# Rescheduling of the PE, ScalarE and VectorE streams: first norm statistics, recurrent output loop, and the tail of the attention block running into its output projection

A Trainium2 kernel in raw Bass, reviewed for correctness before it was run.

## The reference

~~~python
import math
import jax, jax.numpy as jnp
from jax import lax
import numpy as np
D_MODEL = 2048
BATCH = 1
SEQ = 256
DEPTH = 2
PLE_DIM = 256
D_A = D_MODEL // 2
A_GROUPS = 8
CONV_A_WIDTH = 31
D_B = D_MODEL // 2
RG_HEADS = 8
RG_HEAD_DIM = D_B // RG_HEADS
CONV_B_WIDTH = 4
RG_C = 8.0
SB_HEADS = 16
SB_HEAD_DIM = D_MODEL // SB_HEADS
BLOCK_Q = 128
D_FF = 4 * D_MODEL
N_EVEN = (DEPTH + 1) // 2
N_ODD = DEPTH // 2
EPS = 1e-6
D_IN_REC = 2 * D_A + 2 * D_B
kernel_name = "hybrid_conformer_rglru_stickbreaking_trunk"
def rms_norm(x, g):
    xf = x.astype(jnp.float32)
    y = xf * lax.rsqrt(jnp.mean(xf * xf, axis=-1, keepdims=True) + EPS)
    return (y * g.astype(jnp.float32)).astype(x.dtype)
def layer_norm(x, g, b):
    xf = x.astype(jnp.float32)
    mu = jnp.mean(xf, axis=-1, keepdims=True)
    var = jnp.mean(jnp.square(xf - mu), axis=-1, keepdims=True)
    y = (xf - mu) * lax.rsqrt(var + EPS)
    return (y * g.astype(jnp.float32) + b.astype(jnp.float32)).astype(x.dtype)
def causal_depthwise_conv(x, w, b):
    k_width = w.shape[0]
    out = lax.conv_general_dilated(
        x, w[:, None, :].astype(x.dtype), window_strides=(1,), padding=[(k_width - 1, 0)],
        dimension_numbers=("NWC", "WIO", "NWC"), feature_group_count=x.shape[-1])
    return out + b
def rg_lru(x, w_a, b_a, w_x, b_x, lam):
    bsz, seq, ch = x.shape
    xh = x.reshape(bsz, seq, RG_HEADS, RG_HEAD_DIM)
    r = jax.nn.sigmoid(jnp.einsum("bshi,hij->bshj", xh, w_a).reshape(bsz, seq, ch) + b_a)
    i = jax.nn.sigmoid(jnp.einsum("bshi,hij->bshj", xh, w_x).reshape(bsz, seq, ch) + b_x)
    log_a = -RG_C * r.astype(jnp.float32) * jax.nn.softplus(-lam.astype(jnp.float32))
    a = jnp.exp(log_a)
    mult = jnp.sqrt(-jnp.expm1(2.0 * log_a))
    u = mult * (i * x).astype(jnp.float32)
    def combine(c1, c2):
        a1, u1 = c1
        a2, u2 = c2
        return a1 * a2, a2 * u1 + u2
    _, h = lax.associative_scan(combine, (a, u), axis=1)
    return h.astype(x.dtype)
def conv_recurrent_mixer(hn, w_in, conv_a_w, conv_a_b, ln_a_g, ln_a_b,
                         conv_b_w, conv_b_b, w_rg_a, b_rg_a, w_rg_x, b_rg_x, rg_lambda, w_out):
    u = hn @ w_in
    a_val, a_gate, xr, gr = jnp.split(u, [D_A, 2 * D_A, 2 * D_A + D_B], axis=-1)
    ya = a_val * jax.nn.sigmoid(a_gate)
    ya = causal_depthwise_conv(ya, conv_a_w, conv_a_b)
    ya = jax.nn.silu(layer_norm(ya, ln_a_g, ln_a_b))
    xr = causal_depthwise_conv(xr, conv_b_w, conv_b_b)
    yb = rg_lru(xr, w_rg_a, b_rg_a, w_rg_x, b_rg_x, rg_lambda) * jax.nn.gelu(gr)
    return jnp.concatenate([ya, yb], axis=-1) @ w_out
def stick_breaking_attention(q, k, v):
    bsz, nh, seq, dh = q.shape
    n_blocks = seq // BLOCK_Q
    scale = 1.0 / math.sqrt(dh)
    q_blocks = q.reshape(bsz, nh, n_blocks, BLOCK_Q, dh).transpose(2, 0, 1, 3, 4)
    key_pos = jnp.arange(seq)
    def one_block(args):
        q_blk, blk_idx = args
        z = jnp.einsum("bhqd,bhkd->bhqk", q_blk, k,
                       preferred_element_type=jnp.float32) * scale
        q_pos = blk_idx * BLOCK_Q + jnp.arange(BLOCK_Q)
        mask = key_pos[None, :] < q_pos[:, None]
        log_one_minus = jnp.where(mask, -jax.nn.softplus(z), 0.0)
        key_axis = log_one_minus.ndim - 1
        tail = lax.cumsum(log_one_minus, axis=key_axis, reverse=True) - log_one_minus
        log_w = jax.nn.log_sigmoid(z) + tail
        w = jnp.where(mask, jnp.exp(log_w), 0.0)
        return jnp.einsum("bhqk,bhkd->bhqd", w.astype(v.dtype), v)
    out = lax.map(one_block, (q_blocks, jnp.arange(n_blocks)))
    return out.transpose(1, 2, 0, 3, 4).reshape(bsz, nh, seq, dh)
def stick_breaking_mixer(hn, w_qkv, w_o):
    bsz, seq, _ = hn.shape
    qkv = hn @ w_qkv
    q, k, v = jnp.split(qkv, 3, axis=-1)
    to_heads = lambda t: t.reshape(bsz, seq, SB_HEADS, SB_HEAD_DIM).transpose(0, 2, 1, 3)
    o = stick_breaking_attention(to_heads(q), to_heads(k), to_heads(v))
    o = o.transpose(0, 2, 1, 3).reshape(bsz, seq, D_MODEL)
    return o @ w_o
def squared_relu_mlp(hn, w_up, w_down):
    return jnp.square(jax.nn.relu(hn @ w_up)) @ w_down
def setup_inputs(seed: int = 0) -> dict:
    key = jax.random.key(seed)
    ks = jax.random.split(key, 32)
    f32 = jnp.float32
    nrm = lambda k, shape, fan_in: jax.random.normal(k, shape, f32) * (fan_in ** -0.5)
    gain = lambda k, shape: 1.0 + 0.05 * jax.random.normal(k, shape, f32)
    small = lambda k, shape: 0.02 * jax.random.normal(k, shape, f32)
    a_c = jax.random.uniform(ks[16], (N_EVEN, D_B), f32, 0.9, 0.999)
    a0 = a_c ** (1.0 / RG_C)
    rg_lambda = jnp.log(a0) - jnp.log1p(-a0)
    return {
        "x": jax.random.normal(ks[0], (BATCH, SEQ, D_MODEL), f32),
        "p": jax.random.normal(ks[1], (DEPTH, BATCH, SEQ, PLE_DIM), f32),
        "norm_mix_g": gain(ks[2], (DEPTH, D_MODEL)),
        "norm_mlp_g": gain(ks[3], (DEPTH, D_MODEL)),
        "norm_ple_g": gain(ks[4], (DEPTH, D_MODEL)),
        "norm_f_g": gain(ks[5], (D_MODEL,)),
        "w_in_rec": nrm(ks[6], (N_EVEN, D_MODEL, D_IN_REC), D_MODEL),
        "conv_a_w": nrm(ks[7], (N_EVEN, CONV_A_WIDTH, D_A), CONV_A_WIDTH),
        "conv_a_b": small(ks[8], (N_EVEN, D_A)),
        "ln_a_g": gain(ks[9], (N_EVEN, D_A)),
        "ln_a_b": small(ks[10], (N_EVEN, D_A)),
        "conv_b_w": nrm(ks[11], (N_EVEN, CONV_B_WIDTH, D_B), CONV_B_WIDTH),
        "conv_b_b": small(ks[12], (N_EVEN, D_B)),
        "w_rg_a": nrm(ks[13], (N_EVEN, RG_HEADS, RG_HEAD_DIM, RG_HEAD_DIM), RG_HEAD_DIM),
        "b_rg_a": small(ks[14], (N_EVEN, D_B)),
        "w_rg_x": nrm(ks[15], (N_EVEN, RG_HEADS, RG_HEAD_DIM, RG_HEAD_DIM), RG_HEAD_DIM),
        "b_rg_x": small(ks[17], (N_EVEN, D_B)),
        "rg_lambda": rg_lambda,
        "w_out_rec": nrm(ks[18], (N_EVEN, D_A + D_B, D_MODEL), D_A + D_B),
        "w_qkv": nrm(ks[19], (N_ODD, D_MODEL, 3 * D_MODEL), D_MODEL),
        "w_o_attn": nrm(ks[20], (N_ODD, D_MODEL, D_MODEL), D_MODEL),
        "w_mlp_up": nrm(ks[21], (DEPTH, D_MODEL, D_FF), D_MODEL),
        "w_mlp_down": nrm(ks[22], (DEPTH, D_FF, D_MODEL), D_FF),
        "w_ple_proj": nrm(ks[23], (DEPTH, PLE_DIM, D_MODEL), PLE_DIM),
        "w_ple_gate": nrm(ks[24], (DEPTH, D_MODEL, D_MODEL), D_MODEL),
    }
def reference(x, p, norm_mix_g, norm_mlp_g, norm_ple_g, norm_f_g, w_in_rec, conv_a_w, conv_a_b,
              ln_a_g, ln_a_b, conv_b_w, conv_b_b, w_rg_a, b_rg_a, w_rg_x, b_rg_x, rg_lambda,
              w_out_rec, w_qkv, w_o_attn, w_mlp_up, w_mlp_down, w_ple_proj, w_ple_gate):
    h = x
    for i in range(DEPTH):
        j = i // 2
        hn = rms_norm(h, norm_mix_g[i])
        if i % 2 == 0:
            mix = conv_recurrent_mixer(hn, w_in_rec[j], conv_a_w[j], conv_a_b[j], ln_a_g[j], ln_a_b[j],
                                       conv_b_w[j], conv_b_b[j], w_rg_a[j], b_rg_a[j], w_rg_x[j],
                                       b_rg_x[j], rg_lambda[j], w_out_rec[j])
        else:
            mix = stick_breaking_mixer(hn, w_qkv[j], w_o_attn[j])
        h = h + mix
        h = h + squared_relu_mlp(rms_norm(h, norm_mlp_g[i]), w_mlp_up[i], w_mlp_down[i])
        gate = jax.nn.sigmoid(rms_norm(h, norm_ple_g[i]) @ w_ple_gate[i])
        h = h + (p[i] @ w_ple_proj[i]) * gate
    return rms_norm(h, norm_f_g)
_drawn_inputs = setup_inputs
def setup_inputs(seed=0):
    import zlib
    import numpy as np
    out = dict(_drawn_inputs(seed))
    spreads = {}
    factors = {'norm_ple_g': 7.326, 'conv_a_b': 3.157, 'ln_a_b': 6.832, 'b_rg_a': 52.824, 'b_rg_x': 29.04}
    for name, (base, spread) in spreads.items():
        noise = np.random.default_rng([zlib.crc32(name.encode()), seed]).standard_normal(out[name].shape)
        drawn = base * np.exp(spread * noise) if base else spread * noise
        out[name] = __import__('jax').numpy.asarray(drawn.astype(out[name].dtype))
    for name, factor in factors.items():
        out[name] = (out[name] * factor).astype(out[name].dtype)
    return out
~~~

## The kernel before

This version passed the check below.

Parts that the change does not touch are left out, as marked.

~~~python
from contextlib import ExitStack
import concourse.bass as bass
from concourse import mybir
P = 128
D = 2048
T = 256
FF = 4 * D
PLE = 256
DA = D // 2
DB = D // 2
CA = 31
CB = 4
DH = 128
NT = D // P
NG = D // T
CHUNK = 1024
NRAW = 4
NSPL = 8
EPS = 1e-6
PAD_A = CA - 1
PAD_B = CB - 1
XRP = PAD_B + T + 1
ALU = mybir.AluOpType
ACT = mybir.ActivationFunctionType
F32 = mybir.dt.float32
F32R = mybir.dt.float32r
AX_X = mybir.AxisListType.X
G_REC, C_REC = 0, 2
C_RG = 8
G_GLU, C_GLU = 8, 34
G_OUTB, C_OUTB = 16, 66
G_PLE0, C_PLE0 = 24, 82
G_OUTA, C_OUTA = 32, 87
G_MLP0, C_MLP0 = 40, 103
G_GATE0, C_GATE0 = 104, 359
G_QKV, C_QKV = 112, 391
# ... lines 37 to 40 left out
CHUNKS = 812
H_OUTB, H_OUTA, H_MLP0, H_GATE0, H_OUT1, H_MLP1, H_GATE1 = 0, 8, 16, 48, 56, 64, 96
NDG = 14
CA_PE = 24
CSTEPS = 39
LAM_STEPS = 17
GAIN = 0
CONV_A_W = GAIN + 7 * NT
CONV_A_B = CONV_A_W + 8 * CA
LN_G = CONV_A_B + 8
LN_B = LN_G + 8
CONV_B_W = LN_B + 8
CONV_B_B = CONV_B_W + 8 * CB
RG_BA = CONV_B_B + 8
RG_BX = RG_BA + 8
LAMBDA = RG_BX + 8
NPAR = LAMBDA + 8
def trunk(nc, xT, pT, par, w_in, w_rg_a, w_rg_x, w_out, w_qkv, w_o, w_up, w_down, w_proj, w_gate, outT):
    with ExitStack() as ctx:
        def sb(name, shape, dt=F32):
            return ctx.enter_context(nc.sbuf_tensor(name, shape, dt))
        def sem(name):
            return ctx.enter_context(nc.semaphore(name))
# ... lines 64 to 81 left out
        XA = sb("XA", [P, NT, 2, T], F32R)
        with nc.sbuf_tensor("glu", [P, 8, PAD_A + T], F32) as glu, \
                nc.sbuf_tensor("xrp", [P, 2, XRP], F32) as xrp, \
                nc.sbuf_tensor("rest", [P, 8 * 2 * T - 8 * (PAD_A + T) - 2 * XRP], F32), \
                nc.sbuf_tensor("rg", [P, 8, 2, T], F32) as rg:
            pass
        XB = sb("XB", [P, NT, 2, T], F32R)
        with nc.sbuf_tensor("qk0", [P, 2, 2, 2, T], F32R) as qk0, nc.sbuf_tensor("v0", [P, 2, 2, T], F32R) as v0, \
                nc.sbuf_tensor("te", [P, 2, 384], F32) as te:
            pass
        pp = sb("pp", [P, NT, T])
        with nc.sbuf_tensor("wrg", [P, 2, 4, 2, 256], F32R) as wrg:
            pass
        with nc.sbuf_tensor("mlt", [P, 8, T], F32) as mlt, nc.sbuf_tensor("dec", [P, 8, T], F32) as dec:
            pass
        with nc.sbuf_tensor("y", [P, 8, T], F32) as y, nc.sbuf_tensor("y2", [P, T], F32) as y2, \
                nc.sbuf_tensor("dg", [P, NDG, P], F32) as dg, nc.sbuf_tensor("ident", [P, P], F32) as ident:
# ... lines 99 to 104 left out
        ps = ctx.enter_context(nc.psum_tensor("ps", [P, 4, 512], F32))
        Z = ctx.enter_context(nc.psum_tensor("Z", [P, 2, 512], F32))
        O = ctx.enter_context(nc.psum_tensor("O", [P, 2, 512], F32))
# ... lines 108 to 193 left out
        def _(sp):
# ... lines 195 to 212 left out
            def mlp(layer, m):
                def up(f, i):
                    for s in range(2):
                        load_group(m + 4 * s, f * 8 + i, w_up[layer], f * D + i * 512 + 256 * s)
                def down(f):
                    with sp.Fori(0, 4) as i:
                        for s in range(2):
# ... lines 220 to 224 left out
                with sp.Fori(1, 4) as f:
                    with sp.Fori(0, 4) as i:
                        up(f, i)
                    down(f)
            def square(m, w):
                load_pair(m, w, (0, 256))
                with sp.Fori(1, 4) as i:
# ... lines 232 to 290 left out
        def _(pool):
# ... lines 292 to 297 left out
            pool.memset(tl[:, 0, 0:P], -1.0)
            pool.memset(tl[:, 1, 0:P], 1.0).then_inc(consts_ready, 1)
            pool.wait_ge(consts_ready, 1)
            pool.affine_select(out=tl[:, 0, P:2 * P], in_=tl[:, 0, 0:P], compare_op=ALU.is_ge, fill=0.0, base=0,
# ... lines 302 to 307 left out
        def _(pe):
            def chunk(b, m, it, x, kt0, first, last, tokens_out=False, releases=1):
                pe.wait_ge(lo_ready, it * 8 + (m + 1))
                w = spl[:, m % NSPL, :, :, :]
                for q in range(4):
                    kt, start, stop = kt0 + q, first and q == 0, last and q == 3
                    for o in range(2):
# ... lines 315 to 318 left out
                        else:
                            pe.matmul(ps[:, b + o, :], w[:, q, 0, c], x[:, kt, :, :], start=start, stop=False)
                            mm = pe.matmul(ps[:, b + o, 0:256], w[:, q, 1, c], x[:, kt, 0, :], start=False, stop=stop)
                mm.then_inc(chunk_used, releases)
            def gemm(g, gi, m, it, x, tiles=None, rows=(0, 4, 8, 12), tokens_out=False, mid=None):
                if counts(g - 1, gi):
                    pe.wait_ge(sum_ready, gi + (g - 1))
                for j, row in enumerate(rows):
                    if mid is not None and j == len(rows) // 2:
                        mid()
                    if tiles is not None:
                        pe.wait_ge(*tiles[j])
                    chunk(2 * (g % 2), m + j, it, x, row, j == 0, j == len(rows) - 1, tokens_out)
            def first_pair(g, m, x, tiles, stat=None, releases=1):
                for j in range(4):
                    pe.wait_ge(*tiles[j])
                    for s in range(2):
                        if j == 0 and g + s > 1:
                            pe.wait_ge(sum_ready, g + s - 1)
                        if j == 3 and s == 1 and stat is not None:
                            stat()
                        chunk(2 * s, m + 2 * j + s, 0, x, 4 * j, j == 0, j == 3,
                              releases=releases if j == 3 and s == 1 else 1)
            def stats(n, columns=False):
                pe.wait_ge(sq_folded, 16 * (n + 1))
                if n > 0:
                    pe.wait_ge(rstd_ready, n)
                mm = pe.matmul(Z[:, 0, 0:256], onesD[:, :], nacc[:, :], start=True, stop=True)
                if columns:
                    for t in range(2):
                        mm = pe.matmul(Z[:, 0, 256 + t:257 + t], nacc[:, t * P:(t + 1) * P], onesD[:, 0:1],
                                       start=False, stop=True, skip_group_check=True)
                mm.then_inc(stat_ready, 1)
            def after_res(f):
                return [(res_tiles, f + 2 * j + 2) for j in range(4)]
            def ple(g, m, layer, units):
                for u in units:
                    c, b = m + 1 + u // 2, 2 * (u % 2)
# ... lines 357 to 368 left out
            def scores(pr, i, s):
                pe.wait_ge(qk_split, i * 6 + (3 * pr + 2))
                if counts(pr, i):
                    pe.wait_ge(logw_cut, i * 2 + pr)
                q, k = qk[s][:, 0, :, :, :], qk[s][:, 1, :, :, :]
                for e in range(2):
# ... lines 375 to 380 left out
            def suffix_sums(pr, i):
# ... lines 382 to 388 left out
                mm.then_inc(logw_ready, 1)
            def values(pr, i, s):
                v = vv[s]
                pe.wait_ge(qk_split, i * 6 + (3 * pr + 3))
                pe.wait_ge(w_split, i * 2 + (pr + 1))
                if counts(pr, i):
                    pe.wait_ge(att_tiles, i * 2 + pr)
                for e in range(2):
                    hc = slice(e * P, (e + 1) * P)
# ... lines 398 to 411 left out
                             [(up_tiles, u + 2 * j + 2) for j in range(4)])
                with pe.Fori(1, 4) as f:
                    with pe.Fori(0, 4) as i:
                        for s in range(2):
                            gemm(g + s, f * 16 + i * 2, m + 4 * s, f * 8 + i, x)
                    with pe.Fori(0, 4) as i:
                        for s in range(2):
                            gemm(g + 8 + s, f * 16 + i * 2, m + 32 + 4 * s, f * 8 + i, hid,
                                 [(up_tiles, f * 8 + (u + 2 * j + 2)) for j in range(4)])
            def square(g, m, x, tiles):
                first_pair(g, m, x, tiles)
                with pe.Fori(1, 4) as i:
                    for s in range(2):
                        gemm(g + s, i * 2, m + 4 * s, i, x, tiles)
            def after_norm(g, m, x, f_in, norm):
                first_pair(g, m, x, after_res(f_in), lambda: stats(norm))
                with pe.Fori(1, 4) as i:
                    for s in range(2):
                        gemm(g + s, i * 2, m + 4 * s, i, x)
            pe.wait_ge(consts_ready, 1)
            first_pair(G_REC, 0, XA, after_res(0), lambda: stats(0), releases=3)
            def rg_head(pair, j):
                B = (Z, O)[j]
                if j == 0:
                    pe.wait_ge(xr_tiles, pair + 1)
                if pair > 0:
                    pe.wait_ge(rg_sum, 2 * pair + j - 1)
                for a in range(2):
                    x, w = XB[:, 8 + 2 * pair + j, :, :], wrg[:, a, pair, :, j * P:(j + 1) * P]
                    pe.matmul(B[:, a, :], w[:, 0, :], x, start=True, stop=False)
                    mm = pe.matmul(B[:, a, 0:256], w[:, 1, :], x[:, 0, :], start=False, stop=True)
                mm.then_inc(rg_done, 1)
            pe.wait_ge(lo_ready, C_RG + 2)
            for i in range(1, 4):
                for s in range(2):
                    gemm(G_REC + 2 * i + s, 0, C_REC + 8 * i + 4 * s, 0, XA)
                    rg_head(i - 1, s)
            rg_head(3, 0)
            rg_head(3, 1)
            def conv(pair, count, tap, n):
                if tap == 0:
                    pe.wait_ge(glu_ready, pair + 1)
                for k in range(tap, tap + n):
                    pe.wait_ge(dg_ready, count + (k + 1))
                    pe.matmul(O[:, 0, 0:256], dg[:, k % NDG, :], glu[:, bass.ds(pair * 2 + 1, 1), k:k + T],
                              start=(k == 0), stop=(k == CA_PE - 1), skip_group_check=True).then_inc(dg_used, 1)
            gemm(G_GLU, 0, C_GLU, 0, XA)
            pe.wait_ge(rg_sum, 8)
# ... lines 460 to 466 left out
            def ln_mean(n):
                pe.wait_ge(ln_part, n)
                pe.matmul(Z[:, 0, 0:256], onesA[:, :], nacc[:, :], start=True, stop=True).then_inc(ln_stat, 1)
            for s in range(NG):
                gemm(G_OUTB + s, 0, C_OUTB + 2 * s, 0, XB, [(yb_tiles, 1)] * 2, (8, 12),
# ... lines 472 to 480 left out
            def pair(s, i, first):
                g, m = G_QKV + 3 * s, C_QKV + 12 * s
                if first:
                    first_pair(g, m, XB, after_res(24), lambda: stats(3, columns=True))
                else:
                    gemm(g, i * 6, m, i * 3, XB)
                    gemm(g + 1, i * 6, m + 4, i * 3, XB, mid=lambda: suffix_sums(s - 1, i))
                gemm(g + 2, i * 6, m + 8, i * 3, XB, tokens_out=True,
                     mid=None if first else lambda: values(s - 1, i, (s - 1) % 2))
                scores(s, i, s)
            pair(0, 0, True)
            pair(1, 0, False)
            with pe.Fori(1, 4) as i:
                pair(0, i, False)
                pair(1, i, False)
            ple(G_PLE1, C_PLE1, 1, range(4))
            suffix_sums(7, 0)
            ple(G_PLE1, C_PLE1, 1, range(4, 8))
            values(7, 0, 1)
            square(G_OUT1, C_OUT1, XA, [(att_tiles, 2 * j + 2) for j in range(4)])
            mlp(G_MLP1, C_MLP1, XB, XA, 32, 4, 32)
            after_norm(G_GATE1, C_GATE1, XB, 40, 5)
            stats(6)
        @block.scalar
        def _(act):
            def copy(out, in_, scale=1.0):
                return act.activation(out, in_, ACT.Copy, scale=scale)
            def split(m, it=0):
                if m < CHUNKS:
# ... lines 510 to 512 left out
                    copy(spl[:, m % NSPL, :, 0, :], raw[:, m % NRAW, :, :]).then_inc(hi_ready, 1)
            def period(m, it, k=4):
                for q in range(k):
                    split(m + NSPL + q, it)
            def split_rg(j):
                m = C_RG + j
                act.wait_ge(raw_landed[m % NRAW], 16 * (m // NRAW + 1))
                copy(wrg[:, j, :, 0, :], raw[:, m % NRAW, :, :]).then_inc(hi_ready, 1)
            def take_cross(g, gi, ready):
                if counts(g, gi):
                    act.wait_ge(sum_ready, gi + g)
                act.wait_ge(*ready)
                b = 2 * (g % 2)
                copy(cross[:, :, :], ps[:, b:b + 2, 256:512]).then_inc(cross_copied, 1)
            def group_done(m, it):
                return chunk_used, it * 8 + (m + 4)
            def group(g, gi, m, it, first=False, later=0):
                if not first:
                    period(m, it, 4 - later)
                    take_cross(g, gi, group_done(m, it))
                else:
                    s, m = g % 2, m - 4 * (g % 2)
                    for q in range(7 * s, 7 + s):
                        split(m + NSPL + q)
                    take_cross(g, 0, (chunk_used, m + 7 + s))
            def norm(n, columns=False):
                act.wait_ge(stat_ready, n + 1)
                r = act.activation(rB[:, :], Z[:, 0, 0:256], ACT.Sqrt, bias=epsb[:, :])
                if columns:
                    r = act.activation(rC[:, :], Z[:, 0, 256:258], ACT.Sqrt, bias=epsb[:, :])
                r.then_inc(root_ready, 1)
            def squares(t0):
                act.activation(tv[:, :, :], h[:, bass.ds(t0, 2), :], ACT.Square).then_inc(sq_ready, 1)
            def res_his(t0, n, X):
                for j in range(2):
                    r = act.activation(X[:, bass.ds(t0 + j, 1), 0, :], h[:, bass.ds(t0 + j, 1), :], ACT.Identity,
                                       scale=gain(n, t0 + j))
                r.then_inc(res_hi, 1)
            def residual(hidx, t0, n, X):
                act.wait_ge(res_ready, hidx + 1)
                squares(t0)
                if X is not None:
                    res_his(t0, n, X)
                else:
# ... lines 557 to 560 left out
                    r.then_inc(out_scaled, 1)
            def up(g, gi, m, it, u, t0, hid, norm_n=None, first=False):
                group(g, gi, m, it, first)
                if norm_n is not None:
# ... lines 565 to 568 left out
                copy(hid[:, bass.ds(t0, 2), 0, :], tv[:, :, :]).then_inc(up_hi, 1)
            def gate(g, gi, m, it, k, hidx, t0, n, X, norm_n=None, first=False):
                group(g, gi, m, it, first, 2)
                if norm_n is not None:
                    norm(norm_n)
                if not first:
                    split(m + 2 + NSPL, it)
                act.wait_ge(gate_scaled, k + 1)
                act.activation(tv[:, :, :], tv[:, :, :], ACT.Sigmoid).then_inc(gate_sig, 1)
                if not first:
                    split(m + 3 + NSPL, it)
                residual(hidx, t0, n, X)
            def out_groups(g, m, hidx, n, X, first=False):
                if first:
                    for s in range(2):
                        group(g + s, 0, m + 4 * s, 0, True)
                        residual(hidx + s, 2 * s, n, X)
                with act.Fori(1 if first else 0, 4) as i:
                    for s in range(2):
                        group(g + s, i * 2, m + 4 * s, i, later=1)
                        split(m + 4 * s + 3 + NSPL, i)
                        residual(i * 2 + (hidx + s), i * 4 + 2 * s, n, X)
            def mlp(g, m, u, hidx, norm_in, hid, n, X):
                for s in range(2):
                    up(g + s, 0, m + 4 * s, 0, u + s, 2 * s, hid, norm_in if s == 0 else None, True)
                with act.Fori(1, 4) as i:
                    for s in range(2):
# ... lines 596 to 637 left out
            act.wait_ge(lam_abs, 1)
            act.activation(small[:, 1, :], small[:, 0, :], ACT.Exp, scale=-1.0).then_inc(lam_exp, 1)
            for f in range(3, 8):
                square_x(f)
# ... lines 642 to 645 left out
            def round_x(c):
                act.wait_ge(xr_step, c * 9 + 9)
                copy(XB[:, bass.ds(c * 2 + 8, 2), 0, :], pp[:, bass.ds(c * 2, 2), :]).then_inc(xr_hi, 1)
            def gelu_gate(c):
                act.wait_ge(gr_scaled, c + 1)
# ... lines 651 to 731 left out
            def glu_pair(c):
                for q in range(8):
                    tap_matrices(c - 1, c * CA_PE - CA_PE, 3 * q, 3)
                    split(C_GLU + NSPL + q, c)
                    if isinstance(c, int) and q == 4:
                        act.wait_ge(rg_vec, 6)
                        copy(XB[:, 8:16, 0, :], pp[:, 0:8, :]).then_inc(rg_act, 1)
                    if q % 4 == 3:
                        take_cross(G_GLU + q // 4, c * 2, group_done(C_GLU + q - 3, c))
# ... lines 741 to 743 left out
            with act.Fori(2, 4) as c:
                glu_pair(c)
            def ple_cross(g, m, layer, units):
                for u in units:
                    take_cross(g + u, 0, (ple_done, 7 * layer + u + 1) if u < 7 else (chunk_used, m + 5))
# ... lines 749 to 760 left out
            for k in range(2):
                act.wait_ge(ln_vec, 3 + k)
                for t in range(4 * k, 4 * k + 4):
                    r = act.activation(y[:, t, :], y[:, t, :], ACT.Silu, scale=par_col(LN_G + t), bias=par_col(LN_B + t))
                    if t == 4 * k + 1:
                        ple_cross(G_PLE0, C_PLE0, 0, (1 + 3 * k,))
                r.then_inc(ln_act, 1)
                ple_cross(G_PLE0, C_PLE0, 0, (2 + 3 * k,))
                act.wait_ge(ln_act, 3 + 2 * k)
                copy(XB[:, 4 * k:4 * k + 4, 0, :], y[:, 4 * k:4 * k + 4, :]).then_inc(ln_act, 1)
                ple_cross(G_PLE0, C_PLE0, 0, (3 + 3 * k,))
            ple_cross(G_PLE0, C_PLE0, 0, (7,))
            period(C_PLE0, 0, 5)
            with act.Fori(0, 2) as i:
                for s in range(4):
                    m = C_OUTA + 2 * s
                    take_cross(G_OUTA + s, i * 4, (chunk_used, i * 8 + (m + 2)))
                    split(m + NSPL, i)
                    act.wait_ge(res_ready, i * 4 + (H_OUTA + s + 1))
                    squares(i * 8 + 2 * s)
                    split(m + NSPL + 1, i)
                    res_his(i * 8 + 2 * s, 1, XA)
            mlp(G_MLP0, C_MLP0, 0, H_MLP0, 1, XB, 2, XA)
            gates(G_GATE0, C_GATE0, 0, H_GATE0, 2, 3, XB)
            def soft_exp(pr, i):
                act.wait_ge(z_ready, i * 2 + (pr + 1))
                act.activation(te[:, :, :], Z[:, :, 0:384], ACT.Abs).then_inc(z_abs, 1)
                act.wait_ge(z_abs, i * 2 + (pr + 1))
                act.activation(te[:, :, :], te[:, :, :], ACT.Exp, scale=-1.0).then_inc(z_exp, 1)
                act.wait_ge(z_exp, i * 2 + (pr + 1))
                act.activation(te[:, :, :], te[:, :, :], ACT.Ln, bias=1.0).then_inc(z_log, 1)
            def soft_round(pr, i):
                act.wait_ge(soft_ready, i * 2 + (pr + 1))
                copy(ws[:, :, 0, :], tl[:, :, :]).then_inc(soft_hi, 1)
            def weights_exp(pr, i):
                act.wait_ge(logw_cut, i * 2 + (pr + 1))
                act.activation(tl[:, :, :], te[:, :, :], ACT.Exp).then_inc(w_exp, 1)
            def weights_round(pr, i):
                act.wait_ge(w_ready, i * 2 + (pr + 1))
                copy(ws[:, :, 0, :], tl[:, :, :]).then_inc(w_hi, 1)
            def out_round(pr, i):
                act.wait_ge(o_ready, i * 2 + (pr + 1))
                copy(XA[:, bass.ds(i * 4 + 2 * pr, 2), 0, :], O[:, :, 0:256]).then_inc(o_hi, 1)
            def qkv(part, s, i, first=False):
                g, m = G_QKV + 3 * s + part, C_QKV + 12 * s + 4 * part
                steps = ((soft_exp, soft_round, None, None), (None, None, weights_exp, weights_round),
                         (None, None, None, out_round))[part]
                if first and part < 2:
                    group(g, 0, m, 0, True)
                else:
                    for q in range(4):
# ... lines 812 to 814 left out
                if not (first and part < 2):
                    take_cross(g, i * 6, group_done(m, i * 3))
                if first and part == 0:
                    norm(3, columns=True)
                act.wait_ge(qk_scaled, i * 6 + (3 * s + part + 1))
                out = vv[s][:, :, 0, :] if part == 2 else qk[s][:, part, :, 0, :]
                copy(out, tv[:, :, :]).then_inc(qk_hi, 1)
            for s in range(2):
                for part in range(3):
                    qkv(part, s, 0, first=(s == 0))
            with act.Fori(1, 4) as i:
                for s in range(2):
                    for part in range(3):
                        qkv(part, s, i)
            soft_exp(7, 0)
            ple_cross(G_PLE1, C_PLE1, 1, range(2))
            soft_round(7, 0)
            ple_cross(G_PLE1, C_PLE1, 1, range(2, 4))
            weights_exp(7, 0)
            ple_cross(G_PLE1, C_PLE1, 1, range(4, 6))
            weights_round(7, 0)
            ple_cross(G_PLE1, C_PLE1, 1, range(6, 8))
            period(C_PLE1, 0, 5)
            out_round(7, 0)
            out_groups(G_OUT1, C_OUT1, H_OUT1, 4, XB, True)
            mlp(G_MLP1, C_MLP1, 32, H_MLP1, 4, XA, 5, XB)
            gates(G_GATE1, C_GATE1, 8, H_GATE1, 5, 6, None)
            norm(6)
        @block.vector
        def _(dve):
            def split(m, it=0):
                if m < CHUNKS:
                    dve.wait_ge(hi_ready, it * 8 + (m + 1))
                    s = spl[:, m % NSPL, :, :, :]
                    dve.tensor_tensor(s[:, :, 1, :], raw[:, m % NRAW, :, :], s[:, :, 0, :].bitcast(F32),
                                      ALU.subtract).then_inc(lo_ready, 1)
            def split_rg(j):
                m = C_RG + j
                dve.wait_ge(hi_ready, m + 1)
                s = wrg[:, j, :, :, :]
                dve.tensor_tensor(s[:, :, 1, :], raw[:, m % NRAW, :, :], s[:, :, 0, :].bitcast(F32),
                                  ALU.subtract).then_inc(lo_ready, 1)
            def period(m, it, k=4):
                for q in range(k):
                    split(m + NSPL + q, it)
            def group(g, gi, m, it, first=False, later=0):
                if not first:
                    period(m, it, 4 - later)
                else:
                    s = g % 2
                    for q in range(7 * s, 7 + s):
                        split(m - 4 * s + NSPL + q)
                take_sum(g, gi)
            def lo_of(X, t0, n, v):
                return dve.tensor_tensor(X[:, bass.ds(t0, n), 1, :], v, X[:, bass.ds(t0, n), 0, :].bitcast(F32),
                                         ALU.subtract)
            def take_sum(g, gi, out=None):
                b = 2 * (g % 2)
                dve.wait_ge(cross_copied, gi + (g + 1))
                dve.tensor_tensor(tv[:, :, :] if out is None else out, cross[:, :, :], ps[:, b:b + 2, 0:256],
                                  ALU.add).then_inc(sum_ready, 1)
            def scaled(g, gi, out, done):
                dve.wait_ge(sum_ready, gi + (g + 1))
                dve.tensor_tensor(out, tv[:, :, :], bcast(rB[:, :], 2), ALU.mult).then_inc(done, 1)
            def norm(n, columns=False):
# ... lines 880 to 885 left out
            def clear(n):
# ... lines 887 to 889 left out
                dve.wait_ge(nacc_clear, n + 1)
            def fold(f):
                dve.wait_ge(sq_ready, f + 1)
                dve.tensor_tensor(tv[:, 0, :], tv[:, 0, :], tv[:, 1, :], ALU.add).then_inc(sq_folded, 1)
                dve.wait_ge(sq_folded, f * 2 + 1)
                dve.tensor_tensor(nacc[:, :], nacc[:, :], tv[:, 0, :], ALU.add).then_inc(sq_folded, 1)
                dve.wait_ge(sq_folded, f * 2 + 2)
            def res_los(f, t0, n, X):
                dve.wait_ge(res_hi, f + 1)
                for j in range(2):
# ... lines 900 to 903 left out
            def add_h(hidx, t0, first=False):
                if not first:
                    dve.wait_ge(res_ready, hidx - 7)
                ht = h[:, bass.ds(t0, 2), :]
                dve.tensor_tensor(ht, ht, tv[:, :, :], ALU.add).then_inc(res_ready, 1)
                dve.wait_ge(res_ready, hidx + 1)
            def residual(f, t0, n, X):
                fold(f)
                if X is not None:
                    res_los(f, t0, n, X)
            def up(g, gi, m, it, u, t0, hid, norm_n=None, first=False):
                group(g, gi, m, it, first)
                if norm_n is not None:
                    norm(norm_n)
                dve.wait_ge(sum_ready, gi + (g + 1))
                dve.scalar_tensor_tensor(out=tv[:, :, :], in0=tv[:, :, :], scalar=0.0, in1=bcast(rB[:, :], 2),
                                         op0=ALU.max, op1=ALU.mult).then_inc(up_relu, 1)
                dve.wait_ge(up_hi, u + 1)
                lo_of(hid, t0, 2, tv[:, :, :]).then_inc(up_tiles, 1)
                dve.wait_ge(up_tiles, u + 1)
            def down(g, gi, m, it, hidx, t0, first=False, later=0):
                group(g, gi, m, it, first, later)
                dve.wait_ge(sum_ready, gi + (g + 1))
                add_h(hidx, t0)
            def gate(g, gi, m, it, k, f, hidx, t0, n, X, norm_n=None, first=False):
                group(g, gi, m, it, first, 2)
                if norm_n is not None:
                    norm(norm_n)
                    clear(n)
                scaled(g, gi, tv[:, :, :], gate_scaled)
                if not first:
                    split(m + 2 + NSPL, it)
                dve.wait_ge(gate_sig, k + 1)
                dve.tensor_tensor(tv[:, :, :], tv[:, :, :], pp[:, bass.ds(t0, 2), :], ALU.mult).then_inc(gate_mul, 1)
                dve.wait_ge(gate_mul, k + 1)
                add_h(hidx, t0)
                if not first:
                    split(m + 3 + NSPL, it)
                residual(f, t0, n, X)
            def out_groups(g, m, hidx, f, n, X, first=False):
                clear(n)
                if first:
                    for s in range(2):
                        down(g + s, 0, m + 4 * s, 0, hidx + s, 2 * s, True)
                        residual(f + s, 2 * s, n, X)
                with dve.Fori(1 if first else 0, 4) as i:
                    for s in range(2):
                        down(g + s, i * 2, m + 4 * s, i, i * 2 + (hidx + s), i * 4 + 2 * s, later=1)
                        split(m + 4 * s + 3 + NSPL, i)
                        residual(i * 2 + (f + s), i * 4 + 2 * s, n, X)
            def mlp(g, m, u, hidx, norm_in, hid, f_out, n, X):
                for s in range(2):
                    up(g + s, 0, m + 4 * s, 0, u + s, 2 * s, hid, norm_in if s == 0 else None, True)
                with dve.Fori(1, 4) as i:
                    for s in range(2):
# ... lines 959 to 988 left out
            def link(ins):
                steps[0] += 1
                ins.then_inc(lam_chain, 1)
                dve.wait_ge(lam_chain, steps[0])
            dve.wait_ge(par_landed, 16)
            dve.wait_ge(consts_ready, 2)
# ... lines 995 to 1030 left out
            def x_rest(c):
                dve.wait_ge(xr_hi, c + 1)
                lo_of(XB, c * 2 + 8, 2, pp[:, bass.ds(c * 2, 2), :]).then_inc(xr_tiles, 1)
            def gate_value(c):
                take_sum(G_REC + 1, c * 2)
# ... lines 1036 to 1152 left out
            def glu_pair(c):
                for q in range(8):
# ... lines 1155 to 1161 left out
                    if isinstance(c, int) and q == 6:
                        dve.wait_ge(rg_act, 8)
                        lo_of(XB, 8, 8, pp[:, 0:8, :]).then_inc(yb_tiles, 1)
                glu_gate(c, lambda: conv_end(c - 1))
            glu_pair(1)
            with dve.Fori(2, 4) as c:
                glu_pair(c)
            def ple_sums(g, units):
                for u in units:
                    take_sum(g + u, 0, pp[:, 2 * u:2 * u + 2, :])
# ... lines 1172 to 1195 left out
            for k in range(2):
                yk = y[:, 4 * k:4 * k + 4, :]
                dve.tensor_tensor(yk, yk, bcast(nacc[:, :], 4), ALU.mult).then_inc(ln_vec, 1)
                ple_sums(G_PLE0, (k,))
            ple_sums(G_PLE0, (2,))
            for k in range(2):
                dve.wait_ge(ln_act, 4 + 2 * k)
                lo_of(XB, 4 * k, 4, y[:, 4 * k:4 * k + 4, :]).then_inc(ya_tiles, 1)
                ple_sums(G_PLE0, range(3, 6) if k == 0 else range(6, 8))
            period(C_PLE0, 0, 5)
            dve.wait_ge(ln_vec, 4)
            clear(1)
            with dve.Fori(0, 2) as i:
                for s in range(4):
                    take_sum(G_OUTA + s, i * 4)
                    dve.wait_ge(sum_ready, i * 4 + (G_OUTA + s + 1))
                    add_h(i * 4 + (H_OUTA + s), i * 8 + 2 * s)
                    split(C_OUTA + 2 * s + NSPL, i)
                    fold(i * 4 + (8 + s))
                    split(C_OUTA + 2 * s + 1 + NSPL, i)
                    res_los(i * 4 + (8 + s), i * 8 + 2 * s, 1, XA)
            mlp(G_MLP0, C_MLP0, 0, H_MLP0, 1, XB, 16, 2, XA)
            gates(G_GATE0, C_GATE0, 0, 24, H_GATE0, 2, 3, XB)
            z = Z[:, :, 0:384]
            def keep_earlier_keys(done):
                d = tl[:, :, :].rearrange("p e (b n) -> p e b n", n=P)[:, :, 0:3:2, :]
                dve.tensor_tensor(d, d, mask[:, :].unsqueeze(1).unsqueeze(1).broadcast_to([P, 2, 2, P]),
                                  ALU.mult).then_inc(done, 1)
            def soft_sum(pr, i):
                dve.wait_ge(z_log, i * 2 + (pr + 1))
                dve.scalar_tensor_tensor(out=tl[:, :, :], in0=z, scalar=0.0, in1=te[:, :, :],
                                         op0=ALU.max, op1=ALU.add).then_inc(soft_raw, 1)
                dve.wait_ge(soft_raw, i * 2 + (pr + 1))
                keep_earlier_keys(soft_ready)
            def soft_rest(pr, i):
                dve.wait_ge(soft_hi, i * 2 + (pr + 1))
                dve.tensor_tensor(ws[:, :, 1, :], tl[:, :, :], ws[:, :, 0, :].bitcast(F32),
                                  ALU.subtract).then_inc(soft_split, 1)
            def weights_cut(pr, i):
                dve.wait_ge(logw_ready, i * 2 + (pr + 1))
                dve.tensor_scalar(te[:, :, :], z, 0.0, None, ALU.min).then_inc(logw_cut, 1)
            def weights_mask(pr, i):
                dve.wait_ge(w_exp, i * 2 + (pr + 1))
                keep_earlier_keys(w_ready)
            def weights_rest(pr, i):
                dve.wait_ge(w_hi, i * 2 + (pr + 1))
                dve.tensor_tensor(ws[:, :, 1, :], tl[:, :, :], ws[:, :, 0, :].bitcast(F32),
                                  ALU.subtract).then_inc(w_split, 1)
            def out_rest(pr, i):
                dve.wait_ge(o_hi, i * 2 + (pr + 1))
                lo_of(XA, i * 4 + 2 * pr, 2, O[:, :, 0:256]).then_inc(att_tiles, 1)
            def qkv(part, s, i, first=False):
                g, m = G_QKV + 3 * s + part, C_QKV + 12 * s + 4 * part
                steps = ((soft_sum, soft_rest, None, None), (None, None, weights_cut, weights_mask),
                         (None, None, None, out_rest))[part]
                if first and part < 2:
                    group(g, 0, m, 0, True)
# ... lines 1253 to 1273 left out
                X = vv[s] if part == 2 else qk[s][:, part, :, :, :]
                lo_of(X, 0, 2, tv[:, :, :]).then_inc(qk_split, 1)
                dve.wait_ge(qk_split, i * 6 + (3 * s + part + 1))
            for s in range(2):
                for part in range(3):
                    qkv(part, s, 0, first=(s == 0))
            with dve.Fori(1, 4) as i:
                for s in range(2):
                    for part in range(3):
                        qkv(part, s, i)
            ple_sums(G_PLE1, range(2))
            soft_sum(7, 0)
            soft_rest(7, 0)
            ple_sums(G_PLE1, range(2, 4))
            weights_cut(7, 0)
            ple_sums(G_PLE1, range(4, 6))
            weights_mask(7, 0)
            weights_rest(7, 0)
            ple_sums(G_PLE1, range(6, 8))
            period(C_PLE1, 0, 5)
            out_rest(7, 0)
            out_groups(G_OUT1, C_OUT1, H_OUT1, 32, 4, XB, True)
            mlp(G_MLP1, C_MLP1, 32, H_MLP1, 4, XA, 40, 5, XB)
            gates(G_GATE1, C_GATE1, 8, 48, H_GATE1, 5, 6, None)
            norm(6)
            dve.wait_ge(out_scaled, 8)
            for q in range(4):
                hq = h[:, 4 * q:4 * q + 4, :]
                dve.tensor_tensor(hq, hq, bcast(rB[:, :], 4), ALU.mult).then_inc(out_ready, 1)
def _columns(a, n):
    import numpy as np
    return np.asarray(a).reshape(-1, n, P).transpose(2, 0, 1).reshape(P, -1)
def kernel(x, p, norm_mix_g, norm_mlp_g, norm_ple_g, norm_f_g, w_in_rec, conv_a_w, conv_a_b, ln_a_g, ln_a_b,
# ... lines 1307 to 1323 left out
    aps = {k: nc.dram_tensor(f"in_{k}", v.shape, mybir.dt.from_np(v.dtype), kind="ExternalInput").ap()
           for k, v in ins.items()}
    out = nc.dram_tensor("outT", (D, T), F32, kind="ExternalOutput").ap()
# ... lines 1327 to 1330 left out
~~~

## The change

The edit removes stalls at three places where the engines wait on each other. The first norm's statistics matmul moves behind the whole first chunk pair, and the recurrent output loop reuses the common `period` and `residual` helpers. All eight units of the second PLE projection run before the last pair's suffix sums, and the rest of that pair's softmax-like steps are threaded between the weight splits of the first output groups through a `steps` table. To free `te` early, the clipped log weights and their exponential now both live in `tl`.

~~~diff
--- before.py
+++ after.py
@@ -328,10 +328,12 @@
                         mid()
                     if tiles is not None:
                         pe.wait_ge(*tiles[j])
                     chunk(2 * (g % 2), m + j, it, x, row, j == 0, j == len(rows) - 1, tokens_out)
-            def first_pair(g, m, x, tiles, stat=None, releases=1):
+            def first_pair(g, m, x, tiles, stat=None, releases=1, mid=None):
                 for j in range(4):
+                    if j == 2 and mid is not None:
+                        mid()
                     pe.wait_ge(*tiles[j])
                     for s in range(2):
                         if j == 0 and g + s > 1:
                             pe.wait_ge(sum_ready, g + s - 1)
@@ -417,10 +419,10 @@
                     with pe.Fori(0, 4) as i:
                         for s in range(2):
                             gemm(g + 8 + s, f * 16 + i * 2, m + 32 + 4 * s, f * 8 + i, hid,
                                  [(up_tiles, f * 8 + (u + 2 * j + 2)) for j in range(4)])
-            def square(g, m, x, tiles):
-                first_pair(g, m, x, tiles)
+            def square(g, m, x, tiles, mid):
+                first_pair(g, m, x, tiles, mid=mid)
                 with pe.Fori(1, 4) as i:
                     for s in range(2):
                         gemm(g + s, i * 2, m + 4 * s, i, x, tiles)
             def after_norm(g, m, x, f_in, norm):
@@ -428,9 +430,10 @@
                 with pe.Fori(1, 4) as i:
                     for s in range(2):
                         gemm(g + s, i * 2, m + 4 * s, i, x)
             pe.wait_ge(consts_ready, 1)
-            first_pair(G_REC, 0, XA, after_res(0), lambda: stats(0), releases=3)
+            first_pair(G_REC, 0, XA, after_res(0), releases=3)
+            stats(0)
             def rg_head(pair, j):
                 B = (Z, O)[j]
                 if j == 0:
                     pe.wait_ge(xr_tiles, pair + 1)
@@ -492,13 +495,11 @@
             pair(1, 0, False)
             with pe.Fori(1, 4) as i:
                 pair(0, i, False)
                 pair(1, i, False)
-            ple(G_PLE1, C_PLE1, 1, range(4))
+            ple(G_PLE1, C_PLE1, 1, range(8))
             suffix_sums(7, 0)
-            ple(G_PLE1, C_PLE1, 1, range(4, 8))
-            values(7, 0, 1)
-            square(G_OUT1, C_OUT1, XA, [(att_tiles, 2 * j + 2) for j in range(4)])
+            square(G_OUT1, C_OUT1, XA, [(att_tiles, 2 * j + 2) for j in range(4)], lambda: values(7, 0, 1))
             mlp(G_MLP1, C_MLP1, XB, XA, 32, 4, 32)
             after_norm(G_GATE1, C_GATE1, XB, 40, 5)
             stats(6)
         @block.scalar
@@ -525,15 +526,17 @@
                 b = 2 * (g % 2)
                 copy(cross[:, :, :], ps[:, b:b + 2, 256:512]).then_inc(cross_copied, 1)
             def group_done(m, it):
                 return chunk_used, it * 8 + (m + 4)
-            def group(g, gi, m, it, first=False, later=0):
+            def group(g, gi, m, it, first=False, later=0, steps={}):
                 if not first:
                     period(m, it, 4 - later)
                     take_cross(g, gi, group_done(m, it))
                 else:
                     s, m = g % 2, m - 4 * (g % 2)
                     for q in range(7 * s, 7 + s):
+                        if q in steps:
+                            steps[q]()
                         split(m + NSPL + q)
                     take_cross(g, 0, (chunk_used, m + 7 + s))
             def norm(n, columns=False):
                 act.wait_ge(stat_ready, n + 1)
@@ -577,12 +580,12 @@
                 act.activation(tv[:, :, :], tv[:, :, :], ACT.Sigmoid).then_inc(gate_sig, 1)
                 if not first:
                     split(m + 3 + NSPL, it)
                 residual(hidx, t0, n, X)
-            def out_groups(g, m, hidx, n, X, first=False):
+            def out_groups(g, m, hidx, n, X, first=None):
                 if first:
                     for s in range(2):
-                        group(g + s, 0, m + 4 * s, 0, True)
+                        group(g + s, 0, m + 4 * s, 0, True, steps=first)
                         residual(hidx + s, 2 * s, n, X)
                 with act.Fori(1 if first else 0, 4) as i:
                     for s in range(2):
                         group(g + s, i * 2, m + 4 * s, i, later=1)
@@ -774,13 +777,10 @@
             with act.Fori(0, 2) as i:
                 for s in range(4):
                     m = C_OUTA + 2 * s
                     take_cross(G_OUTA + s, i * 4, (chunk_used, i * 8 + (m + 2)))
-                    split(m + NSPL, i)
-                    act.wait_ge(res_ready, i * 4 + (H_OUTA + s + 1))
-                    squares(i * 8 + 2 * s)
-                    split(m + NSPL + 1, i)
-                    res_his(i * 8 + 2 * s, 1, XA)
+                    period(m, i, 2)
+                    residual(i * 4 + (H_OUTA + s), i * 8 + 2 * s, 1, XA)
             mlp(G_MLP0, C_MLP0, 0, H_MLP0, 1, XB, 2, XA)
             gates(G_GATE0, C_GATE0, 0, H_GATE0, 2, 3, XB)
             def soft_exp(pr, i):
                 act.wait_ge(z_ready, i * 2 + (pr + 1))
@@ -793,9 +793,9 @@
                 act.wait_ge(soft_ready, i * 2 + (pr + 1))
                 copy(ws[:, :, 0, :], tl[:, :, :]).then_inc(soft_hi, 1)
             def weights_exp(pr, i):
                 act.wait_ge(logw_cut, i * 2 + (pr + 1))
-                act.activation(tl[:, :, :], te[:, :, :], ACT.Exp).then_inc(w_exp, 1)
+                act.activation(tl[:, :, :], tl[:, :, :], ACT.Exp).then_inc(w_exp, 1)
             def weights_round(pr, i):
                 act.wait_ge(w_ready, i * 2 + (pr + 1))
                 copy(ws[:, :, 0, :], tl[:, :, :]).then_inc(w_hi, 1)
             def out_round(pr, i):
@@ -826,18 +826,14 @@
                 for s in range(2):
                     for part in range(3):
                         qkv(part, s, i)
             soft_exp(7, 0)
-            ple_cross(G_PLE1, C_PLE1, 1, range(2))
+            ple_cross(G_PLE1, C_PLE1, 1, range(3))
             soft_round(7, 0)
-            ple_cross(G_PLE1, C_PLE1, 1, range(2, 4))
-            weights_exp(7, 0)
-            ple_cross(G_PLE1, C_PLE1, 1, range(4, 6))
-            weights_round(7, 0)
-            ple_cross(G_PLE1, C_PLE1, 1, range(6, 8))
+            ple_cross(G_PLE1, C_PLE1, 1, range(3, 8))
             period(C_PLE1, 0, 5)
-            out_round(7, 0)
-            out_groups(G_OUT1, C_OUT1, H_OUT1, 4, XB, True)
+            out_groups(G_OUT1, C_OUT1, H_OUT1, 4, XB, {
+                0: lambda: weights_exp(7, 0), 1: lambda: weights_round(7, 0), 4: lambda: out_round(7, 0)})
             mlp(G_MLP1, C_MLP1, 32, H_MLP1, 4, XA, 5, XB)
             gates(G_GATE1, C_GATE1, 8, H_GATE1, 5, 6, None)
             norm(6)
         @block.vector
@@ -856,14 +852,16 @@
                                   ALU.subtract).then_inc(lo_ready, 1)
             def period(m, it, k=4):
                 for q in range(k):
                     split(m + NSPL + q, it)
-            def group(g, gi, m, it, first=False, later=0):
+            def group(g, gi, m, it, first=False, later=0, steps={}):
                 if not first:
                     period(m, it, 4 - later)
                 else:
                     s = g % 2
                     for q in range(7 * s, 7 + s):
+                        if q in steps:
+                            steps[q]()
                         split(m - 4 * s + NSPL + q)
                 take_sum(g, gi)
             def lo_of(X, t0, n, v):
                 return dve.tensor_tensor(X[:, bass.ds(t0, n), 1, :], v, X[:, bass.ds(t0, n), 0, :].bitcast(F32),
@@ -920,10 +918,10 @@
                                          op0=ALU.max, op1=ALU.mult).then_inc(up_relu, 1)
                 dve.wait_ge(up_hi, u + 1)
                 lo_of(hid, t0, 2, tv[:, :, :]).then_inc(up_tiles, 1)
                 dve.wait_ge(up_tiles, u + 1)
-            def down(g, gi, m, it, hidx, t0, first=False, later=0):
-                group(g, gi, m, it, first, later)
+            def down(g, gi, m, it, hidx, t0, first=False, later=0, steps={}):
+                group(g, gi, m, it, first, later, steps)
                 dve.wait_ge(sum_ready, gi + (g + 1))
                 add_h(hidx, t0)
             def gate(g, gi, m, it, k, f, hidx, t0, n, X, norm_n=None, first=False):
                 group(g, gi, m, it, first, 2)
@@ -939,13 +937,13 @@
                 add_h(hidx, t0)
                 if not first:
                     split(m + 3 + NSPL, it)
                 residual(f, t0, n, X)
-            def out_groups(g, m, hidx, f, n, X, first=False):
+            def out_groups(g, m, hidx, f, n, X, first=None):
                 clear(n)
                 if first:
                     for s in range(2):
-                        down(g + s, 0, m + 4 * s, 0, hidx + s, 2 * s, True)
+                        down(g + s, 0, m + 4 * s, 0, hidx + s, 2 * s, True, steps=first)
                         residual(f + s, 2 * s, n, X)
                 with dve.Fori(1 if first else 0, 4) as i:
                     for s in range(2):
                         down(g + s, i * 2, m + 4 * s, i, i * 2 + (hidx + s), i * 4 + 2 * s, later=1)
@@ -1207,14 +1205,13 @@
             clear(1)
             with dve.Fori(0, 2) as i:
                 for s in range(4):
                     take_sum(G_OUTA + s, i * 4)
+                    split(C_OUTA + 2 * s + NSPL, i)
                     dve.wait_ge(sum_ready, i * 4 + (G_OUTA + s + 1))
                     add_h(i * 4 + (H_OUTA + s), i * 8 + 2 * s)
-                    split(C_OUTA + 2 * s + NSPL, i)
-                    fold(i * 4 + (8 + s))
                     split(C_OUTA + 2 * s + 1 + NSPL, i)
-                    res_los(i * 4 + (8 + s), i * 8 + 2 * s, 1, XA)
+                    residual(i * 4 + (8 + s), i * 8 + 2 * s, 1, XA)
             mlp(G_MLP0, C_MLP0, 0, H_MLP0, 1, XB, 16, 2, XA)
             gates(G_GATE0, C_GATE0, 0, 24, H_GATE0, 2, 3, XB)
             z = Z[:, :, 0:384]
             def keep_earlier_keys(done):
@@ -1232,9 +1229,9 @@
                 dve.tensor_tensor(ws[:, :, 1, :], tl[:, :, :], ws[:, :, 0, :].bitcast(F32),
                                   ALU.subtract).then_inc(soft_split, 1)
             def weights_cut(pr, i):
                 dve.wait_ge(logw_ready, i * 2 + (pr + 1))
-                dve.tensor_scalar(te[:, :, :], z, 0.0, None, ALU.min).then_inc(logw_cut, 1)
+                dve.tensor_scalar(tl[:, :, :], z, 0.0, None, ALU.min).then_inc(logw_cut, 1)
             def weights_mask(pr, i):
                 dve.wait_ge(w_exp, i * 2 + (pr + 1))
                 keep_earlier_keys(w_ready)
             def weights_rest(pr, i):
@@ -1280,20 +1277,16 @@
             with dve.Fori(1, 4) as i:
                 for s in range(2):
                     for part in range(3):
                         qkv(part, s, i)
-            ple_sums(G_PLE1, range(2))
+            ple_sums(G_PLE1, range(3))
             soft_sum(7, 0)
             soft_rest(7, 0)
-            ple_sums(G_PLE1, range(2, 4))
-            weights_cut(7, 0)
-            ple_sums(G_PLE1, range(4, 6))
-            weights_mask(7, 0)
-            weights_rest(7, 0)
-            ple_sums(G_PLE1, range(6, 8))
+            ple_sums(G_PLE1, range(3, 8))
             period(C_PLE1, 0, 5)
-            out_rest(7, 0)
-            out_groups(G_OUT1, C_OUT1, H_OUT1, 32, 4, XB, True)
+            out_groups(G_OUT1, C_OUT1, H_OUT1, 32, 4, XB, {
+                0: lambda: (weights_cut(7, 0), weights_mask(7, 0)), 1: lambda: weights_rest(7, 0),
+                4: lambda: out_rest(7, 0)})
             mlp(G_MLP1, C_MLP1, 32, H_MLP1, 4, XA, 40, 5, XB)
             gates(G_GATE1, C_GATE1, 8, 48, H_GATE1, 5, 6, None)
             norm(6)
             dve.wait_ge(out_scaled, 8)
~~~

## The check

The check is the build for the chip, then a run in the instruction-level simulator with its race detector on. The run must end, and the outputs must be finite and agree with the reference within bounds. The ways it can end:

A. it passes
B. a data race: two accesses to the same memory (SBUF, PSUM or DRAM) that nothing orders, a PSUM bank conflict among them
C. a semaphore race: a wait that different increments can meet, or an increment or clear that is not ordered with a wait and can change what the wait sees
D. deadlock or hang: instructions wait on each other for ever, whether the build finds the cycle, the simulator stops, or the run times out
E. NaN or inf turns up in an output or on the way
F. wrong values: finite, but they differ from the reference by more than the check allows
G. a read of memory that was never written or still holds another tile's data, or an access out of bounds
H. the build refuses the kernel: no space, an operand or instruction that the hardware rules do not allow, or a check of the builder such as low-precision accumulation
I. the chip stops the program with an error

## The review, before the run

**`te` and `pp`.** These overlap. `qk0` (2048 words), `v0` (1024) and `te` (768) are laid out where `pp` (4096) is then allocated. So `te` is `pp[:, 12:15]`, and PLE units 6 and 7 write it through `pp[:, 2 * u:2 * u + 2, :]`.
- `ple_sums(G_PLE1, range(3, 8))` now runs before `weights_cut(7, 0)`. With the old `te` this would have destroyed data; the move to `tl` is what makes it legal.
- The last reader of `te` is `soft_sum`. VectorE waits on `soft_raw` before going on, so unit 6 is ordered after it.
- Units 0 to 5 cover `qk0` and `v0`. Their last PE reads, the scores and values of pair 6, precede `ple` in PE order. VectorE reaches these units only through `cross_copied`.

**`tl`, every trip.** `weights_cut` now overwrites `tl`.
- The ScalarE reader `soft_round` is covered by `soft_hi`, which `soft_rest` waits on.
- The VectorE reader `soft_rest` is covered by `soft_split`, PE `suffix_sums`, then `logw_ready`.
- `weights_exp` in place waits on `logw_cut`, and `weights_mask` waits on `w_exp`. Each read after write has a semaphore.
- `te` reuse by the next `soft_exp` is ordered through `soft_ready`, which ScalarE waited on in `soft_round`.

**Tail deadlock, traced.** G_PLE1 = 136, G_OUT1 = 144, C_PLE1 = 487, C_OUT1 = 492.
- Splitting runs eight ahead, so chunks 487 to 494 are ready when PE starts `ple(..., range(8))`.
- Unit 5 needs sum 3, which VectorE does after `soft_rest`. That needs `soft_round`, which ScalarE reaches after cross 2. Sums 0 to 2 come first on VectorE, so there is no cycle.
- Unit 7 releases five chunks, and `period(C_PLE1, 0, 5)` then prepares 495 to 499.
- In the first output group, q = 0 to 3 need output chunks 0 to 3 used. PE does these at j = 0 and 1, before `mid()`.
- `values(7, 0, 1)` needs `w_split` 8, given by `weights_rest` at q = 1, and `att_tiles` 7, given by pair 6.
- At q = 4, `out_round` waits for `o_ready` 8 and `out_rest` raises `att_tiles` to 8. Only then do the splits need chunks 4 to 6. PE's j = 3 waits for 8. Every wait is met.
- The second group uses only q = 7, so no step runs twice.

**Banks.** `values` writes `O` between chunks that accumulate in `ps`, so the Trainium skill's PSUM page on zero regions raises no clash. `O` is read by ScalarE, then by VectorE after `o_hi`. `Z` is next written by `stats(4)`, long after `logw_cut`. `first_pair` waits for `sum_ready` 143 and 144, the sums of units 6 and 7, before taking the banks.

**`XA`.** `out_round(7)` writes tiles 14 and 15. PE meanwhile reads at most tiles 8 to 11.

**Recurrent output loop.** `tv` goes `take_sum`, `add_h`, `squares`, `fold`, each ordered as before. ScalarE may now run two splits ahead, using different raw slots. Both used chunks are already covered by `take_cross` waiting on `m + 2`. The semaphore targets are unchanged.

**`stats(0)`.** It now follows chunk 7. `releases=3` stays on that chunk, giving `chunk_used` 10. `rg_head` still waits for `xr_tiles`, which depends on the norm read from `Z`. A hang would need split 7 to be placed after `norm(0)` on ScalarE or VectorE. Those lines are left out, but eight pairs of x tiles go with eight chunks, and the norm needs all eight squares. This is the place that deserves the least trust.

**Python.** `square` needs its `mid` argument, and the only call shown passes it. `steps` is a local parameter and does not disturb the `steps[0]` counter in `link`. `first=None` keeps the other calls on the loop path.

**Numerics.** The arithmetic is the same; only a buffer changes.

Chances: A 90, B 3, C 1, D 3, E 0.5, F 1, G 0.5, H 1, I 0.

Forecast: A

## The result

The version passed the check.

## An earlier try

An earlier version of this change read memory that it had not written, or went out of bounds:

~~~text
RuntimeError: Attempt to read data for sbuf tensor pp (id: 33) accessed memory that's potentially conflicting with
  - te (line 90, 
~~~

From that version to this one:

~~~diff
--- before.py
+++ after.py
@@ -788,19 +788,19 @@
                 act.wait_ge(z_abs, i * 2 + (pr + 1))
                 act.activation(te[:, :, :], te[:, :, :], ACT.Exp, scale=-1.0).then_inc(z_exp, 1)
                 act.wait_ge(z_exp, i * 2 + (pr + 1))
                 act.activation(te[:, :, :], te[:, :, :], ACT.Ln, bias=1.0).then_inc(z_log, 1)
             def soft_round(pr, i):
                 act.wait_ge(soft_ready, i * 2 + (pr + 1))
                 copy(ws[:, :, 0, :], tl[:, :, :]).then_inc(soft_hi, 1)
             def weights_exp(pr, i):
                 act.wait_ge(logw_cut, i * 2 + (pr + 1))
-                act.activation(tl[:, :, :], te[:, :, :], ACT.Exp).then_inc(w_exp, 1)
+                act.activation(tl[:, :, :], tl[:, :, :], ACT.Exp).then_inc(w_exp, 1)
             def weights_round(pr, i):
                 act.wait_ge(w_ready, i * 2 + (pr + 1))
                 copy(ws[:, :, 0, :], tl[:, :, :]).then_inc(w_hi, 1)
             def out_round(pr, i):
                 act.wait_ge(o_ready, i * 2 + (pr + 1))
                 copy(XA[:, bass.ds(i * 4 + 2 * pr, 2), 0, :], O[:, :, 0:256]).then_inc(o_hi, 1)
             def qkv(part, s, i, first=False):
                 g, m = G_QKV + 3 * s + part, C_QKV + 12 * s + 4 * part
                 steps = ((soft_exp, soft_round, None, None), (None, None, weights_exp, weights_round),
@@ -1224,19 +1224,19 @@
                                          op0=ALU.max, op1=ALU.add).then_inc(soft_raw, 1)
                 dve.wait_ge(soft_raw, i * 2 + (pr + 1))
                 keep_earlier_keys(soft_ready)
             def soft_rest(pr, i):
                 dve.wait_ge(soft_hi, i * 2 + (pr + 1))
                 dve.tensor_tensor(ws[:, :, 1, :], tl[:, :, :], ws[:, :, 0, :].bitcast(F32),
                                   ALU.subtract).then_inc(soft_split, 1)
             def weights_cut(pr, i):
                 dve.wait_ge(logw_ready, i * 2 + (pr + 1))
-                dve.tensor_scalar(te[:, :, :], z, 0.0, None, ALU.min).then_inc(logw_cut, 1)
+                dve.tensor_scalar(tl[:, :, :], z, 0.0, None, ALU.min).then_inc(logw_cut, 1)
             def weights_mask(pr, i):
                 dve.wait_ge(w_exp, i * 2 + (pr + 1))
                 keep_earlier_keys(w_ready)
             def weights_rest(pr, i):
                 dve.wait_ge(w_hi, i * 2 + (pr + 1))
                 dve.tensor_tensor(ws[:, :, 1, :], tl[:, :, :], ws[:, :, 0, :].bitcast(F32),
                                   ALU.subtract).then_inc(w_split, 1)
             def out_rest(pr, i):
                 dve.wait_ge(o_hi, i * 2 + (pr + 1))
~~~

## Which parts matter

Each of these was run through the same check:

- the change without its part at lines 581 to 797 (from `def out_groups(g, m, hidx, n, X, first=False):`) of the kernel before: deadlocked ("DeadlockException: Deadlock detected! / simulate(): machine quiescent with 16 timeline(s) still parked — deadlock: /   core 0 I-14027: parked on SemWait { wait: SyncWait { sync_type: semaphore, id: 166, ant_name: Some("w_exp"), wait_mode: sem_ge_imm, wait_value: Some(8), wait_reg: None }, receive_overhead_ns: 7 }")

## Why

**Where `te` lies.** The blocks before `pp` hold `qk0` (2·2·2·256 = 2048 words), `v0` (2·2·256 = 1024) and `te` (2·384 = 768). They are released before `pp` is allocated. If `pp` starts at the same place, `te` covers words 3072 to 3839, which is `pp` tiles 12 to 14. PLE units 6 and 7 write tiles 12 to 15 through `pp[:, 2 * u:2 * u + 2, :]`.

**The first risk, decided by the earlier try.** VectorE now runs `ple_sums(G_PLE1, range(3, 8))` before `weights_cut(7, 0)`. With the old output, `weights_cut` would write `te` over the finished PLE product. The earlier try differed only in two lines: `weights_cut` wrote `te` and `weights_exp` read it. It was refused on a read of `pp` "potentially conflicting with" `te`. The message does not name the reader; `pp[:, bass.ds(t0, 2), :]` in `gate` fits. With both lines on `tl` the version passes.

**Why `tl` is free.** `soft_rest` waits for `soft_hi`, so ScalarE has finished reading `tl` when VectorE reaches `weights_cut`. VectorE's own reading in `soft_rest` precedes `logw_ready`, provided that `suffix_sums` waits for `soft_split`; it works from the halves that `soft_rest` completes, but its wait is among the lines left out. `weights_exp` waits for `logw_cut` and `weights_mask` waits for `w_exp`, so the in-place exponential has a semaphore on either side. `te` has its last reader in `soft_sum`, whose `soft_raw` is waited for before unit 6 is summed.

**The second risk: both halves of the step table.** VectorE and ScalarE must each run their share of the last pair. VectorE's step 0 is `weights_cut` and then `weights_mask`, which waits for `w_exp` at 0·2 + 7 + 1 = 8. The eighth increment comes only from ScalarE's step 0, `weights_exp(7, 0)`.

Without the part at lines 581 to 797, ScalarE's `out_groups` still takes the first-pair branch, since a non-empty dict is true. It then calls `group` without `steps=first`, so the three calls vanish. In code order, VectorE stands at `weights_mask` and no ScalarE instruction ahead raises `w_exp`. The run stopped with a timeline parked at exactly that wait, `wait_value: Some(8)`. That part also holds the `weights_exp` line and ScalarE's half of the recurrent output loop, so the run does not isolate those two.

**The third risk: where the steps fall.** A split at q refills the slot of output chunk q, so it has to wait until that chunk is used (the wait itself is among the lines left out).
- Steps 0 and 1 come before splits 0 and 1. PE uses chunks 0 to 3 at j = 0 and 1, before `mid()`.
- `values(7, 0, 1)` waits there for `w_split` 8, which step 1 gives.
- Step 4 then meets `o_ready`, and `out_rest` raises `att_tiles` to the 8 that j = 3 waits for.
- The second group covers only q = 7, so no step repeats.

Moving step 1 to q = 5 would close a cycle. Split 4 would need chunk 4, PE would reach chunk 4 only after `values`, and `values` would wait for that step. Not run.

**PE's order.** Unit 5 needs the sum of unit 3, which follows `soft_rest` on VectorE. `soft_rest` needs `soft_round`, which ScalarE places after cross 2. Sums 0 to 2 stand before `soft_sum`, so the chain ends.

**Not settled.** The `stats(0)` move and the recurrent output loop were not isolated by any run; the whole version's pass covers them together with the rest. Some lines on which they rest are left out.

## On a chip

The simulator pass shows order and agreement in the model. It gives no timing, so nothing shown says that the stalls shrank. ScalarE's `Exp` is a table fit with an error budget of 400 ULP (the Trainium skill's ScalarE pages); the exponentials' accuracy in this kernel was not measured on a chip.

## The review in hindsight

The forecast was right. The deciding step was to compute that `te` is `pp[:, 12:15]`, and to see that summing units 6 and 7 before `weights_cut(7, 0)` "would have destroyed data; the move to `tl` is what makes it legal". The earlier try, which lacked only that move, was refused on exactly this pair of tensors.

The tail trace also held. The review placed each step against the chunk its split waits for, and found `w_split`, `o_ready` and `att_tiles` all met. It did not spell out that ScalarE's `steps=first` is the only source of the eighth `w_exp`, which the run with that part left out shows.

Its least trusted place, `stats(0)`, gave no trouble. Saying that the deciding lines are left out was fair.

## What to carry to other kernels

When a step is moved past another, look for buffers that share bytes under different names, and compute the overlap in words. Here `te` lay under `pp`, and one order needed a different buffer from the other. When work is passed as a table of steps to several engines, check that each engine really calls its share: a dropped argument can leave a wait whose last increment is not in the program. Then compare each step's position with what its neighbouring waits need.
